# A change to a kernel

A Trainium2 kernel in Tile for eight cores. Each change is traced through the code before it is run; then its result is given, and at the end why.

## The inputs

From the reference program:

~~~python
D_MODEL = 1024
BATCH = 1
SEQ = 1024
DEPTH = 2
NSA_HEADS = 8
NSA_KV_GROUPS = 2
NSA_HPG = NSA_HEADS // NSA_KV_GROUPS
NSA_HEAD_DIM = 64
NSA_WIDTH = NSA_HEADS * NSA_HEAD_DIM
NSA_KV_WIDTH = NSA_KV_GROUPS * NSA_HEAD_DIM
NSA_N_KV = 6
CMP_BLOCK = 32
CMP_STRIDE = 16
SEL_BLOCK = 64
SEL_TOP_N = 16
WINDOW = 512
NSA_QBLOCK = 64
POOL_WINDOWS = (2, 4, 8, 16)
POOL_GROUPS = len(POOL_WINDOWS)
POOL_WIDTH = D_MODEL - NSA_WIDTH
POOL_GROUP_DIM = POOL_WIDTH // POOL_GROUPS
A_IN = NSA_WIDTH + NSA_N_KV * NSA_KV_WIDTH + 3 * NSA_HEADS + POOL_WIDTH
GLA_HEADS = 4
GLA_KEY_WIDTH = D_MODEL // 2
GLA_VAL_WIDTH = D_MODEL
GLA_DK = GLA_KEY_WIDTH // GLA_HEADS
GLA_DV = GLA_VAL_WIDTH // GLA_HEADS
GLA_GATE_RANK = 16
GLA_TAU = 16.0
GLA_CHUNK = 64
C_IN = 2 * GLA_KEY_WIDTH + 2 * GLA_VAL_WIDTH + GLA_GATE_RANK
D_FF = 4 * D_MODEL
N_EVEN = (DEPTH + 1) // 2
N_ODD = DEPTH // 2
ALPHA = (2 * DEPTH) ** 0.25
BETA = (8 * DEPTH) ** -0.25
LN_EPS = 1e-5
MASK_VALUE = -1e30
def setup_float32(seed: int = 0) -> dict:
    key = jax.random.key(0)
    ks = jax.random.split(key, 24)
    def nrm(k, shape, scale):
        return jax.random.normal(k, shape, jnp.float32) * scale
    DH = NSA_HEAD_DIM
    return {
        "x": nrm(ks[0], (BATCH, SEQ, D_MODEL), 1.0),
        "a_w_in": nrm(ks[1], (N_EVEN, D_MODEL, A_IN), D_MODEL ** -0.5),
        "a_cmp_pos": nrm(ks[2], (N_EVEN, 2, CMP_BLOCK, DH), 0.1),
        "a_cmp_w1": nrm(ks[3], (N_EVEN, 2, CMP_BLOCK * DH, DH), (CMP_BLOCK * DH) ** -0.5),
        "a_cmp_b1": nrm(ks[4], (N_EVEN, 2, DH), 0.02),
        "a_cmp_w2": nrm(ks[5], (N_EVEN, 2, DH, DH), DH ** -0.5),
        "a_pool_w": nrm(ks[6], (N_EVEN, POOL_GROUPS, POOL_GROUP_DIM, POOL_GROUP_DIM), POOL_GROUP_DIM ** -0.5),
        "a_pool_scale": 1.0 + nrm(ks[7], (N_EVEN, POOL_WIDTH), 0.1),
        "a_w_out": nrm(ks[8], (N_EVEN, D_MODEL, D_MODEL), BETA * D_MODEL ** -0.5),
        "c_w_in": nrm(ks[9], (N_ODD, D_MODEL, C_IN), D_MODEL ** -0.5),
        "c_gate_w2": nrm(ks[10], (N_ODD, GLA_GATE_RANK, GLA_KEY_WIDTH), GLA_GATE_RANK ** -0.5),
        "c_gate_b": nrm(ks[11], (N_ODD, GLA_KEY_WIDTH), 0.1),
        "c_norm_g": 1.0 + nrm(ks[12], (N_ODD, GLA_DV), 0.1),
        "c_w_out": nrm(ks[13], (N_ODD, D_MODEL, D_MODEL), BETA * D_MODEL ** -0.5),
        "ln1_g": 1.0 + nrm(ks[14], (DEPTH, D_MODEL), 0.05),
        "ln1_b": nrm(ks[15], (DEPTH, D_MODEL), 0.02),
        "ln2_g": 1.0 + nrm(ks[16], (DEPTH, D_MODEL), 0.05),
        "ln2_b": nrm(ks[17], (DEPTH, D_MODEL), 0.02),
        "mlp_w1": nrm(ks[18], (DEPTH, D_MODEL, D_FF), D_MODEL ** -0.5),
        "mlp_w2": nrm(ks[19], (DEPTH, D_FF, D_MODEL), BETA * D_FF ** -0.5),
    }
def setup_float32(seed=0):
    import zlib
    import numpy as np
    out = dict(_drawn_inputs(seed))
    spreads = {}
    factors = {'a_cmp_pos': 8.0, 'a_cmp_b1': 24.772, 'c_gate_b': 5.588, 'c_norm_g': 2.812}
    for name, (base, spread) in spreads.items():
        noise = np.random.default_rng([zlib.crc32(name.encode()), seed]).standard_normal(out[name].shape)
        drawn = base * np.exp(spread * noise) if base else spread * noise
        out[name] = __import__('jax').numpy.asarray(drawn.astype(out[name].dtype))
    for name, factor in factors.items():
        out[name] = (out[name] * factor).astype(out[name].dtype)
    return out
def setup_inputs():
    return {k: jnp.asarray(v).astype(jnp.bfloat16) for k, v in setup_float32(0).items()}
~~~

## The kernel

This version passes the check below. Parts that the changes do not touch are left out, as marked.

~~~python
import numpy as np
import ml_dtypes
import concourse.bass as bass
from concourse import mybir
from concourse.libnrt import PhysicalAddress, get_dma_mask_from_physical, logical_to_physical_core_id
ACT = mybir.ActivationFunctionType
OP = mybir.AluOpType
AX = mybir.AxisListType
BF = mybir.dt.bfloat16
F32 = mybir.dt.float32
NEG = -1e30
ALPHA = 4.0 ** 0.25
EPS = 1e-5
NR2 = 5
POOLW = (2, 4, 8, 16)
G8 = [list(range(8))]
def input_shard_spec():
    return {
        "a_pool_w": (None, ("core_a", "core_b"), None, "hbm"),
        "a_pool_scale": (None, ("core_a", "core_b", "hbm")),
        "mlp_w1": (None, None, "hbm"),
        "mlp_w2": (None, "hbm", None),
    }
def _consts():
    i = np.arange(128)
    eye = np.eye(128)
    cmask = np.where(i[None, :] <= i[:, None], 0.0, NEG)
    wmask = np.where(i[None, :] > i[:, None], 0.0, NEG)
# ... lines 29 to 32 left out
    cmn = cm[:, :64].reshape(8, 128, 64).transpose(1, 0, 2).reshape(128, 512)
    big = np.concatenate([eye, cmask, cmask.T, wmask, wmask.T, cmn, cm.T], axis=1)
    bands = np.zeros((4, 128, 3, 128))
    for g, w in enumerate(POOLW):
        d = i[None, :] - i[:, None]
        bands[g, :, 0] = np.where((d + 128) < w, 1.0 / w, 0.0)
        inw = (d >= 0) & (d < w)
        bands[g, :, 1] = np.where(inw, 1.0 / w, 0.0) - eye
        bands[g, :, 2] = np.where(inw, 1.0 / np.minimum(i[None, :] + 1, w), 0.0) - eye
    bf = ml_dtypes.bfloat16
    same = (i[:, None] // 64) == (i[None, :] // 64)
# ... lines 44 to 48 left out
def kernel(tc, ins, outs):
# ... lines 50 to 55 left out
    V, S, T, P = nc.vector, nc.scalar, nc.tensor, nc.gpsimd
# ... lines 57 to 59 left out
    E = mybir.EngineType
    S.preload_act_table_set("natural_log_exp_and_others")
    with tc.sbuf_pool(name="ps_", bufs=1) as cst, \
# ... lines 63 to 67 left out
        def bank(dt=F32):
            if dt == BF:
                return psb.tile([128, 1024], BF, name="bank", tag="bank")
            return psb.tile([128, 512], F32, name="bank", tag="bank")
        def wide():
            return psw.tile([128, 1024], F32, name="wide", tag="wide")
        def warm(n, src):
            junk = bank()
            for _ in range(n):
                T.matmul(junk[:], src[:, 0:128], src[:, 0:512], start=True, stop=True)
        def exchange(dst, src, **kw):
            with tc.collective(replica_groups=G8, shared_outs=[dst], sems=1) as cc:
                (recv,) = cc.sems
                inc = cc.remote_dma_broadcast_einops(dst, src, remote_sem=recv, **kw)
                cc.wait_inc(recv, inc, acquire=[dst])
                return cc.last_trigger
        def swap_with_neighbour(pairs):
            with tc.collective(replica_groups=G8, shared_outs=[d[:] for d, _ in pairs], sems=2) as cc:
# ... lines 86 to 88 left out
                for arm in tc.SwitchCoreId([E.Pool]):
                    dest = logical_to_physical_core_id(arm.logical ^ 1, arm.node_id_4, trn_type="TRN2")
                    mask = get_dma_mask_from_physical(int(arm) % 128, dest)
                    counts.add(bin(mask).count("1"))
                    for d, s_ in pairs:
                        cc.remote_dma(d[:], s_[:], remote_sem=recv,
# ... lines 95 to 102 left out
        wkv = asb.tile([128, 8, 640], BF, name="wkv")
        wq = asb.tile([128, 8, 512], BF, name="wq")
        wgu = asb.tile([128, 8, 664], BF, name="wgu")
        msk = asb.tile([128, 2176], BF, name="msk")
        big = cst.tile([128, 128], BF, name="big")
        wz = asb.tile([128, 512], BF, name="wz")
        V.memset(wz[:], 0.0)
        warm(9, wz)
        xown = cst.tile([128, 1024], BF, name="xown")
# ... lines 112 to 118 left out
        pos = asb.tile([32, 2, 64], BF, name="pos")
        nc.sync.dma_start(out=pos[:], in_=ins["a_cmp_pos"][0].rearrange("j s d -> s j d"))
        nc.sync.dma_start(out=wgu[:, :, 408:664], in_=wr[:, :, 1560:1816])
        sA = asb.tile([128, 8, 384], BF, name="sA")
        rA = asb.tile([128, 8, 384], BF, name="rA")
        P.memset(rA[64:128, :, 0:256], 1.0)
        P.memset(rA[64:128, :, 256:384], 0.0)
        sB = asb.tile([128, 8, 392], BF, name="sB")
        rB = asb.tile([128, 8, 392], BF, name="rB")
# ... lines 128 to 130 left out
        wb = asb.tile([128, 32, 128], BF, name="wb")
        P.memset(wb[0:64, :, 64:128], 0.0)
        P.memset(wb[64:128, :, 0:64], 0.0)
        eye = big[:]
        cmask = msk[:, 128:256]
        cmaskT = msk[:, 256:384]
# ... lines 137 to 140 left out
        forty = cst.tile([128, 1], F32, name="forty")
        V.memset(forty[:], 40.0)
        vt = cst.tile([68, 128], BF, name="vt")
        V.memset(vt[:], 0.0)
        bsc = asb.tile([128, 2], BF, name="bsc")
        cw2 = asb.tile([128, 128], BF, name="cw2")
        P.memset(cw2[:], 0.0)
        bands = asb.tile([128, 3, 128], BF, name="bands")
        pw = asb.tile([128, 128], BF, name="pw")
        P.memset(pw[:, 0:64], 0.0)
        fc = cst.tile([128, 384], BF, name="fc")
        cwa = cst.tile([128, 8, 16], BF, name="cwa")
        cwin = ins["c_w_in"][0].rearrange("(k p) c -> p k c", p=128)
        gw2 = cst.tile([128, 512], BF, name="gw2")
        P.memset(gw2[:], 0.0)
        def first_loads():
            i = nc.sync.dma_start(out=wgu[:, :, 0:408], in_=wr[:, :, 1152:1560])
            tc.add_manual_dep(i.ins, ready.ins.name, sync_dep, reason="exchange first")
            for j in range(2):
                js = slice(j * 64, (j + 1) * 64)
                i = nc.sync.dma_start(out=wb[js, :, js], in_=ins["a_cmp_w1"][0, j].rearrange("(s d) o -> d s o", d=64))
                tc.add_manual_dep(i.ins, ready.ins.name, sync_dep, reason="exchange first")
            nc.sync.dma_start(out=bsc[:, 0:1], in_=ins["a_cmp_b1"][0].rearrange("j (o e) -> (j o) e", e=1))
            nc.sync.dma_start(out=bsc[64:128, 1:2], in_=ins["a_pool_scale"][0].rearrange("(o e) -> o e", e=1))
        def second_loads():
            res = [
                nc.sync.dma_start(out=bands[:].rearrange("p a b -> p (a b)"),
                                  in_=bands_d[bass.ds(pid // 2 * 128, 128), :]),
                nc.sync.dma_start(out=pw[:, 64:128], in_=ins["a_pool_w"][0, 0]),
            ]
            for j in range(2):
                js = slice(j * 64, (j + 1) * 64)
                res.append(nc.sync.dma_start(out=cw2[js, js], in_=ins["a_cmp_w2"][0, j]))
            res.append(nc.sync.dma_start(out=msk[:, 640:2176], in_=big_d[:, 640:2176]))
            for i in res:
                tc.add_manual_dep(i.ins, ready.ins.name, sync_dep, reason="exchange first")
        def late_loads():
            for n, nm in enumerate(("ln1_g", "ln1_b", "ln2_g", "ln2_b")):
                nc.sync.dma_start(out=vt[n * 16:(n + 1) * 16, :],
                                  in_=ins[nm][:, :].rearrange("i (k p) -> (i k) p", p=128))
            nc.sync.dma_start(out=vt[66:68, :],
                              in_=ins["c_norm_g"][:, :].rearrange("a (k p) -> (a k) p", p=128))
            nc.sync.dma_start(out=fc[:], in_=f_d[:, :])
            nc.sync.dma_start(out=cwa[:], in_=cwin[:, :, 3072:3088])
            nc.sync.dma_start(out=gw2[0:16, :], in_=ins["c_gate_w2"][0])
            nc.sync.dma_start(out=gw2[16:17, :], in_=ins["c_gate_b"][:, :])
        post = cst.tile([1, 2], F32, name="post")
        V.memset(post[:], 0.0)
        epst = cst.tile([128, 2], F32, name="epst")
        V.memset(epst[:, 0:1], EPS / ALPHA ** 2)
        V.memset(epst[:, 1:2], EPS)
        xoT = asb.tile([128, 8, 128], BF, name="xoT")
        for n in range(2):
            xps = bank(BF)
            for k in range(4):
                T.transpose(xps[:, k * 128:(k + 1) * 128], xown[:, n * 512 + k * 128:n * 512 + (k + 1) * 128], eye)
            (V.tensor_copy if n else S.copy)(xoT[:, n * 4:n * 4 + 4, :],
                                             xps[:, 0:512].rearrange("p (k t) -> p k t", k=4))
        def projT(w, cols):
            p = bank()
            for m, c0 in enumerate(cols):
                for k in range(8):
                    T.matmul(p[:, m * 128:(m + 1) * 128], w[:, k, c0:c0 + 128], xoT[:, k, :],
                             start=(k == 0), stop=(k == 7))
            return p
        def dup(eng, out, src, shape):
            src = src.unsqueeze(1).to_broadcast(shape)
            (eng.copy if eng is S else eng.tensor_copy)(out, src)
        def load_keys(n, eng):
            kvp = projT(wkv, (256 + 256 * n,))
            for g in range(2):
                dup(eng, sA[0:64, g * 4:g * 4 + 4, n * 128:n * 128 + 128], kvp[g * 64:(g + 1) * 64, 0:128], [64, 4, 128])
        def load_queries(n, eng):
            qp = projT(wq, (256 * n, 256 * n + 128))
            q2 = qp[:, 0:256].rearrange("p (m t) -> p m t", m=2)
            for e in range(2):
                o, i_ = sA[0:64, 4 * n + e:4 * n + 4:2, 256:384], q2[e * 64:(e + 1) * 64]
                if eng is S:
                    res = S.mul(o, i_, 0.125)
                else:
                    res = V.tensor_scalar(o, i_, 0.125, None, op0=OP.mult)
            return res
        def put_values(eng, c0, src):
            for g in range(2):
                dup(eng, sB[:, g * 4:g * 4 + 4, c0:c0 + 64], src[:, g * 64:g * 64 + 64], [128, 4, 64])
        def load_values(eng):
            vp = bank()
            for k in range(8):
                T.matmul(vp[:, 0:128], xoT[:, k, :], wkv[:, k, 384:512], start=(k == 0), stop=(k == 7))
            put_values(eng, 128, vp)
        def load_cmp(eng):
            kvp = projT(wkv, (0, 128))
            for m, lo in enumerate((0, 64)):
                for g in range(2):
                    dup(eng, sB[lo:lo + 64, g * 4:g * 4 + 4, 0:128],
                        kvp[g * 64:(g + 1) * 64, m * 128:(m + 1) * 128], [64, 4, 128])
        done = {}
        def load_pool(n, eng):
            upj = bank()
            c0, w = (0, 408) if n == 0 else (408, 256)
            for k in range(8):
                if k == 4:
                    yield
                T.matmul(upj[:, 0:w], xoT[:, k, :], wgu[:, k, c0:c0 + w], start=(k == 0), stop=(k == 7))
            if n == 0:
                S.copy(sB[:, :, 386:389], upj[:, 128:152].rearrange("p (s e) -> p s e", s=8))
                put_values(S, 193, upj)
            u4 = upj[:, w - 256:w].rearrange("p (g c) -> p g c", g=2)
            done["sB"] = (eng.copy if eng is S else eng.tensor_copy)(
                sB[:, n * 4:n * 4 + 4, 258:386].rearrange("p (g e) c -> p g e c", g=2),
                u4.unsqueeze(2).to_broadcast([128, 2, 2, 128]))
# ... lines 252 to 254 left out
        def rdma(dst, src):
            i = nc.sync.dma_start(out=dst, in_=src)
            n = len(rd)
            if gate[1] > 0:
                gate[1] -= 1
                tc.add_manual_dep(i.ins, gate[0].ins.name, sync_dep, reason="exchange first")
            if n >= 3:
                tc.add_manual_dep(i.ins, rd[n - 3].ins.name, sync_dep, reason="few loads in flight")
            rd.append(i)
        pools = [ring] * 10
        taken = [0]
        def slot():
            p = pools[taken[0] % len(pools)]
            taken[0] += 1
            return p.tile([128, 4096], BF, name="rw", tag="rw")
        def rload(k, src):
            t = slot()
            v = t[:].rearrange("p (k c) -> p k c", k=k)
            for n in range(2):
                ks = slice(n * k // 2, (n + 1) * k // 2)
                rdma(v[:, ks], src[:, ks])
            return v
        aw = ins["a_w_out"][0]
        def load_wo():
            res = []
            for n in range(2):
                cs = slice(n * 512, (n + 1) * 512)
                v = slot()[:].rearrange("p (k c) -> p k c", k=8)
                rdma(v[0:64], aw[0:512, cs].rearrange("(r p) c -> p r c", p=64))
                rdma(v[64:128], aw[512:1024, cs].rearrange("(r p) c -> p r c", p=64))
                res.append(v)
            return res
        def load_mlp(l, cs):
            w1 = ins["mlp_w1"][l].rearrange("(k p) c -> p k c", p=128)
            w2 = ins["mlp_w2"][l].rearrange("(m k p) c -> m p k c", p=128, k=4)
            res = []
            for c in cs:
                if c < 4:
                    res.append(rload(8, w1[:, :, c * 512:(c + 1) * 512]))
                else:
                    res.append(rload(4, w2[c - 4]))
            return res
        def load_cw(n):
            return rload(8, cwin[:, :, n * 512:(n + 1) * 512])
        posT = asb.tile([128, 32], BF, name="posT")
        bias1 = asb.tile([128, 1], F32, name="bias1")
        psc = asb.tile([128, 1], F32, name="psc")
        def conv_bias():
            cp2 = bank()
            for s in range(32):
                if s == 16:
                    yield
                T.matmul(cp2[:, 0:1], wb[:, s, :], posT[:, s:s + 1], start=(s == 0), stop=(s == 31))
            yield
            V.tensor_tensor(bias1[:], cp2[:, 0:1], bsc[:, 0:1], op=OP.add)
            P.tensor_scalar(psc[64:128], bsc[64:128, 1:2], 1.0 / ALPHA, None, op0=OP.mult)
            yield
        vT = cst.tile([128, 68], F32, name="vT")
        vTa = cst.tile([128, 68], F32, name="vTa")
        def vectors():
            vps = bank(BF)
            T.transpose(vps[:, 0:68], vt[:], eye[0:68, 0:68])
            V.tensor_copy(vT[:], vps[:, 0:68])
            V.tensor_scalar(vTa[:], vT[:], 1.0 / ALPHA, None, op0=OP.mult)
        qd = asb.tile([128, 3, 8, 128], BF, name="qd")
        nm = asb.tile([128, 3, 8], F32, name="nm")
        def row_max(i):
            qz = rA[:, i, 256:384]
            groups = [(0, 1)] if i < 4 else [(0,), (1,)]
            for bs in groups:
                sn = wide()
                for n, b in enumerate(bs):
                    j0 = 0 if b == 0 else max(0, i - 4)
                    nt = i - j0 + 1
                    for t0 in range(0, nt, 4):
# ... lines 330 to 332 left out
                        T.matmul(o, qz, rA[:, j0 + t0:j0 + t1, b * 128:b * 128 + 128],
                                 start=True, stop=not (far or t1 == nt))
                        if far:
                            T.matmul(o[:, 0:128], eye, wmask, start=False, stop=True)
                        if t1 == nt:
                            T.matmul(o[:, (t1 - t0 - 1) * 128:(t1 - t0) * 128], eye, cmask, start=False, stop=True)
                if len(bs) == 2:
                    V.tensor_reduce(nm[:, 0:2, i], sn[:].rearrange("p (b c) -> p b c", b=2)[:, :, 0:nt * 128],
# ... lines 341 to 344 left out
        def max_diag(g, engines):
            cs = slice(g * 2, g * 2 + 2)
            for h in range(2):
                hs = slice(h * 64, h * 64 + 64)
                engines[h].tensor_tensor(
                    qd[64:128, 0:2, cs, hs], eye[hs, hs].unsqueeze(1).unsqueeze(1).to_broadcast([64, 2, 2, 64]),
                    nm[hs, 0:2, cs].unsqueeze(3).to_broadcast([64, 2, 2, 64]), op=OP.mult)
        def max_cmp_diag():
            for c in (1, 0):
                for h in range(2):
                    hs, cs = slice(h * 64, h * 64 + 64), slice(c * 4, c * 4 + 4)
                    (V if c else P).tensor_tensor(
                        qd[64:128, 2, cs, hs], eye[hs, hs].unsqueeze(1).to_broadcast([64, 4, 64]),
                        nm[hs, 2, cs].unsqueeze(2).to_broadcast([64, 4, 64]), op=OP.mult)
        gates = asb.tile([128, 8, 3], F32, name="gates")
        gel = asb.tile([128, 128], BF, name="gel")
        P.memset(gel[:], 0.0)
        kC = asb.tile([128, 128], BF, name="kC")
        P.memset(kC[64:128, :], 1.0)
        vc = asb.tile([128, 65], BF, name="vc")
        P.memset(vc[:, 64:65], 1.0)
        h1 = asb.tile([128, 64], F32, name="h1")
        h2 = asb.tile([128, 64], F32, name="h2")
        def gate_values():
            P.tensor_scalar(gates[:], rB[:, :, 386:389], -1.0, 40.0, op0=OP.mult, op1=OP.min)
            S.activation(gates[:], gates[:], ACT.Exp)
            P.tensor_scalar(gates[:], gates[:], 1.0, None, op0=OP.add)
        def compress():
            cp = bank()
# ... lines 374 to 398 left out
        feat = asb.tile([128, 8, 128], BF, name="feat")
        featf = feat[:].rearrange("p s t -> p (s t)")
        rT = asb.tile([128, 1024], BF, name="rT")
        def pooled(n):
            p = bank()
            for tt in range(4):
                t = n * 4 + tt
                o = p[:, tt * 128:(tt + 1) * 128]
                if t > 0:
                    T.matmul(o, rB[:, t - 1, 258:386], bands[:, 0, :], start=True, stop=False)
                T.matmul(o, rB[:, t, 258:386], bands[:, 2 if t == 0 else 1, :], start=(t == 0), stop=True)
            (S.copy if n else V.tensor_copy)(rT[:, n * 512:(n + 1) * 512], p[:])
        def pooled_out(n):
            py = bank()
            T.matmul(py[:], pw[:], rT[:, n * 512:(n + 1) * 512], start=True, stop=True)
            fo = featf[64:128, n * 512:(n + 1) * 512]
            if n:
                V.tensor_scalar(fo, py[64:128, :], psc[64:128], None, op0=OP.mult)
            else:
                S.mul(fo, py[64:128, :], psc[64:128])
        def cmp_max():
            sc = bank()
            for i in range(8):
                o = sc[:, i * 64:(i + 1) * 64]
                T.matmul(o, rA[:, i, 256:384], kC[:, 0:64], start=True, stop=False)
                T.matmul(o, eye, cmn[:, i, :], start=False, stop=True)
            V.tensor_reduce(nm[:, 2, :], sc[:].rearrange("p (i c) -> p i c", i=8), axis=AX.X, op=OP.max, negate=True)
            V.tensor_scalar(nm[:, 2, :], nm[:, 2, :], 1e29, None, op0=OP.min)
        ob = [asb.tile([128, 3, 2, 128], BF, name="ob%d" % g_) for g_ in range(4)]
# ... lines 428 to 431 left out
        def scores(g):
# ... lines 433 to 441 left out
            while todo:
# ... lines 443 to 458 left out
                pt = asb.tile([128, 512], BF, name="pt", tag="pt", bufs=20)
# ... lines 460 to 464 left out
        def cmp_scores():
            for c in (1, 0):
                st = bank()
                T.matmul(st[:], kC[:], qd[:, 2, c * 4:c * 4 + 4, :], start=True, stop=False)
                T.matmul(st[:], eye, cmt[:, c * 512:c * 512 + 512], start=False, stop=True)
                pt = asb.tile([128, 512], BF, name="ptc%d" % c)
                S.activation(pt[:], st[:], ACT.Exp)
                for m in range(4):
                    pts[(2, 0, c * 4 + m)] = pt[:, m * 128:(m + 1) * 128]
                yield
# ... lines 475 to 490 left out
        def normalize(gs, lo, hi):
            co = asb.tile([128, 2, 3, 2], F32, name="co", bufs=2)
            nb = hi - lo
            for n, g in enumerate(gs):
                V.scalar_tensor_tensor(co[:, n, 0:nb], os_[g][:, lo:hi, :, 64], 1e-30,
                                       gates[:, 2 * g:2 * g + 2, lo:hi].rearrange("p i e -> p e i"),
                                       op0=OP.max, op1=OP.mult)
            V.reciprocal(co[:, :, 0:nb], co[:, :, 0:nb])
            for n, g in enumerate(gs):
                V.tensor_tensor(ob[g][:, lo:hi, :, 0:64], os_[g][:, lo:hi, :, 0:64],
                                co[:, n, 0:nb].unsqueeze(3).to_broadcast([128, nb, 2, 64]), op=OP.mult)
        def flip(gs, eng):
            ops = bank()
            for n, g in enumerate(gs):
                for m in range(2):
                    for b in range(3):
                        T.matmul(ops[:, (2 * n + m) * 128:(2 * n + m + 1) * 128], ob[g][:, b, m, :], eye,
                                 start=(b == 0), stop=(b == 2))
            w = len(gs) * 256
            dst = featf[0:64, gs[0] * 256:gs[0] * 256 + w]
            if eng is S:
                S.mul(dst, ops[0:64, 0:w], 1.0 / ALPHA)
            else:
                V.tensor_scalar(dst, ops[0:64, 0:w], 1.0 / ALPHA, None, op0=OP.mult)
        with tc.manual_schedule(engines={E.PE, E.Activation, E.DVE, E.Pool}):
            warm(3, wz)
# ... lines 517 to 524 left out
            pps = bank(BF)
            T.transpose(pps[:, 0:32], pos[:].rearrange("s j d -> s (j d)"), eye[0:32, 0:32])
            V.tensor_copy(posT[:], pps[:, 0:32])
            cmpr = compress()
            rm = {i: row_max(i) for i in range(8)}
            sc = {g_: scores(g_) for g_ in range(4)}
            def take(g_, n=1):
                for _ in range(n):
                    next(sc[g_], None)
# ... lines 534 to 620 left out
        fr = sb.tile([128, 8, 128], BF, name="fr")
# ... lines 622 to 626 left out
        def pair():
            return [psx.tile([128, 512], F32, name="half", tag="half") for _ in range(2)]
        PARTS = ((0, 512), (512, 768), (768, 1024))
        def thirds(last):
            return pair() + [last()]
        def one():
            return psx.tile([128, 512], F32, name="half", tag="half")
        negs = sb.tile([128, 128], BF, name="negs")
        V.memset(negs[:], -1.0)
        ENGINES = {E.PE, E.Activation, E.DVE, E.Pool}
        def layer_norm_stats(y, raw, fill=0, add=None):
            st6 = sb.tile([128, 4, 6], F32, name="st6", bufs=2)
            if add is not None:
                V.tensor_tensor(raw[:, 0:512], y[0][:], add[:, 0:512], op=OP.add)
            for n in range(2):
                V.bn_stats(st6[:, n, :], (y[0] if add is None else raw)[:, n * 256:n * 256 + 256])
            if add is None:
                S.copy(raw[:, 0:512], y[0][:])
                V.bn_stats(st6[:, 2, :], y[1][:, 0:256])
                S.copy(raw[:, 512:768], y[1][:, 0:256])
            else:
                V.tensor_tensor(raw[:, 512:768], y[1][:, 0:256], add[:, 512:768], op=OP.add)
                V.bn_stats(st6[:, 2, :], raw[:, 512:768])
            if fill:
                warm(fill, raw)
            V.bn_stats(st6[:, 3, :], y[2][:, 0:256])
            mv = sb.tile([128, 2], F32, name="mv", bufs=2)
            V.bn_aggr(mv[:], st6[:].rearrange("p a b -> p (a b)"))
            rstd = sb.tile([128, 1], F32, name="rstd", bufs=2)
            S.activation(rstd[:], mv[:, 1:2], ACT.Ln, bias=epst[:, 0:1])
            S.activation(rstd[:], rstd[:], ACT.Exp, scale=-0.5)
            return rstd, mv
        def norm_T(y, gcol, bcol, fill, add=None):
            with tc.manual_schedule(engines=ENGINES):
                return norm_T_(y, gcol, bcol, fill, add)
        def norm_T_(y, gcol, bcol, fill, add):
            raw = sb.tile([128, 1024], BF, name="raw", bufs=2)
            rstd, mv = layer_norm_stats(y, raw, fill, add)
            dm = sb.tile([128, 128], BF, name="dm", bufs=2)
            dr_ = sb.tile([128, 128], BF, name="dr_", bufs=2)
            V.tensor_scalar(dm[:], negs[:], mv[:, 0:1], None, op0=OP.mult)
            V.tensor_copy(raw[:, 768:1024], y[2][:, 0:256])
            V.tensor_scalar(dr_[:], eye, rstd[:], None, op0=OP.mult)
            xn = sb.tile([128, 8, 128], BF, name="xn", bufs=2)
            for k0, nk in ((0, 2), (2, 2), (4, 2), (6, 2)):
                p = bank()
                for k in range(nk):
                    T.matmul(p[:, k * 128:(k + 1) * 128], raw[:, (k0 + k) * 128:(k0 + k + 1) * 128], dr_[:],
                             start=(k == 0), stop=False)
                T.matmul(p[:, 0:nk * 128].rearrange("p (k t) -> p k t", k=nk), dm[:],
                         dr_[:].unsqueeze(1).to_broadcast([128, nk, 128]), start=False, stop=True)
                for kk in range(nk):
                    k = k0 + kk
                    src = p[:, kk * 128:(kk + 1) * 128]
                    if k0 % 4:
                        S.activation(xn[:, k, :], src, ACT.Identity,
                                     bias=vT[:, bcol + k:bcol + k + 1], scale=vT[:, gcol + k:gcol + k + 1])
                    else:
                        V.tensor_scalar(xn[:, k, :], src, vT[:, gcol + k:gcol + k + 1],
                                        vT[:, bcol + k:bcol + k + 1], op0=OP.mult, op1=OP.add)
            return xn, (raw, rstd, mv)
        def res_T(y, xn):
            for k in range(8):
                m, c = (0, k) if k < 4 else (1 + (k - 4) // 2, k % 2)
                T.matmul(y[m][:, c * 128:c * 128 + 128], xn[:, k, :], eye, start=(c == 0), stop=False)
        def load_affine(l):
            res = []
            for nm in ("ln1_g", "ln1_b"):
                t = mb.tile([128, 1024], BF, name=nm, bufs=1)
                rdma(t[:], ins[nm][l:l + 1, :].to_broadcast([128, 1024]))
                res.append(t)
            return res
        def mlp(xn, w, parts, affine):
            raw, rstd, mv = parts
            xp = mb.tile([128, 8, 128], BF, name="xp", bufs=2)
            swap_with_neighbour([(xp, xn)])
            hs = {}
            def up(who, c):
                p = bank()
# ... lines 706 to 716 left out
                rl = mb.tile([128, 512], BF, name="rl", bufs=2)
                S.activation(rl[:], p[:], ACT.Relu, scale=ALPHA ** -0.5)
                h = mb.tile([128, 4, 128], BF, name="h", bufs=8)
                hs[who, c] = h
                return V.tensor_tensor(h[:].rearrange("p a b -> p (a b)"), rl[:], rl[:], op=OP.mult)
            def down(out, who, lo, hi, stop=True):
                for c in range(4):
                    for k in range(4):
                        T.matmul(out, hs[who, c][:, k, :], w[4 + c][:, k, lo:hi],
                                 start=(c == 0 and k == 0), stop=(stop and c == 3 and k == 3))
            ups = [up(who, c) for who in range(2) for c in range(4)]
            nmr = mb.tile([128, 1], F32, name="nmr", bufs=2)
            i = V.tensor_scalar(nmr[:], mv[:, 0:1], rstd[:], -1.0, op0=OP.mult, op1=OP.mult)
            tc.add_manual_dep(i.ins, ups[1].ins.name, sync_dep, reason="after the first hidden units")
            xt = mb.tile([128, 1024], F32, name="xt")
            for n in range(2):
                c = slice(n * 512, n * 512 + 512)
                S.activation(xt[:, c], raw[:, c], ACT.Identity, bias=nmr[:], scale=rstd[:])
                V.tensor_tensor(xt[:, c], xt[:, c], affine[0][:, c], op=OP.mult)
                V.tensor_tensor(xt[:, c], xt[:, c], affine[1][:, c], op=OP.add)
            y = thirds(bank)
            yp = pair()
            mine = [mb.tile([128, 512], BF, name="mine%d" % n) for n in range(2)]
            theirs = [mb.tile([128, 512], BF, name="theirs%d" % n) for n in range(2)]
            for n in range(2):
                down(yp[n][:], 1, n * 512, n * 512 + 512)
                (V.tensor_copy if n else S.copy)(mine[n][:], yp[n][:])
            swap_with_neighbour([(theirs[0], mine[0]), (theirs[1], mine[1])])
            last = mb.tile([128, 256], BF, name="last")
            V.tensor_tensor(xt[:, 0:512], xt[:, 0:512], theirs[0][:], op=OP.add)
            V.tensor_tensor(xt[:, 512:768], xt[:, 512:768], theirs[1][:, 0:256], op=OP.add)
            V.tensor_tensor(last[:], xt[:, 768:1024], theirs[1][:, 256:512], op=OP.add)
            for m, (lo, hi) in enumerate(PARTS):
                down(y[m][:, 0:hi - lo], 0, lo, hi, stop=(m < 2))
            T.matmul(y[2][:, 0:256], eye, last[:], start=False, stop=True)
            return y, xt
        y = thirds(one)
        for m, (lo, hi) in enumerate(PARTS):
            o = y[m][:, 0:hi - lo]
            T.matmul(o, eye, xown[:, lo:hi], start=True, stop=False)
            for k in range(8):
                T.matmul(o, fr[:, k, :], wo[lo // 512][:, k, lo % 512:lo % 512 + hi - lo], start=False, stop=(k == 7))
# ... lines 759 to 776 left out
        with tc.sbuf_pool(name="csb", bufs=1) as cb, \
                tc.manual_schedule(engines={E.PE, E.Activation, E.DVE, E.Pool}):
            order = (0, 2, 1, 3, 4, 6, 5, 7)
            def proj_N(w, out, ks=order):
                for k in ks:
                    T.matmul(out, x2[:, k, :], w(k), start=(k == order[0]), stop=(k == order[-1]))
            def proj_T(w, out):
                for h in range(4):
                    for k in range(8):
                        T.matmul(out[:, h * 128:(h + 1) * 128], w[:, k, h * 128:(h + 1) * 128], x2[:, k, :],
                                 start=(k == 0), stop=(k == 7))
            halves = [slice(0, 256), slice(256, 512)]
            aT = cb.tile([128, 128], BF, name="aT")
            P.memset(aT[:], 1.0)
            us = cb.tile([128, 8, 132], BF, name="us")
            P.memset(us[:, :, 130:132], 0.0)
            pf = cb.tile([128, 8, 128], BF, name="pf")
# ... lines 794 to 804 left out
            za = cb.tile([128, 512], F32, name="za", tag="z0")
            zm = cb.tile([128, 512], F32, name="zm", tag="z1")
            zs = [cb.tile([128, 512], BF, name="zs%d" % n) for n in range(2)]
            for c in halves:
                V.tensor_scalar(za[:, c], z[:, c], -1.0, 40.0, op0=OP.mult, op1=OP.min)
                S.activation(za[:, c], za[:, c], ACT.Exp)
            for c in halves:
                S.activation(za[:, c], za[:, c], ACT.Ln, bias=1.0)
                V.scalar_tensor_tensor(zm[:, c], z[:, c], -1.0, za[:, c], op0=OP.mult, op1=OP.max)
                S.copy(zs[0][:, c], zm[:, c])
            for c in halves:
                V.tensor_tensor(zs[1][:, c], zm[:, c], zs[0][:, c], op=OP.subtract)
            vps = pair()
            vb = [cb.tile([128, 512], BF, name="vb%d" % n) for n in range(2)]
            proj_N(lambda k: cv[0][:, k, :], vps[0][:])
            proj_N(lambda k: cv[1][:, k, :], vps[1][:], order[:3])
            S.copy(vb[0][:], vps[0][:])
            e3p = [bank(), bank()]
            for n, c in enumerate(halves):
# ... lines 824 to 826 left out
            for h in range(4):
                hc = slice(h * 128, (h + 1) * 128)
                for m in range(2):
                    T.matmul(bp[:, hc], zs[m][:, hc], fc[:, 0:128], start=(m == 0), stop=(m == 1))
            bp4 = bp[:].rearrange("p (h t) -> p h t", h=4)
            e3 = cb.tile([128, 512], F32, name="e3")
            khat = cb.tile([128, 512], BF, name="khat")
            for n, c in enumerate(halves):
                S.activation(e3[:, c], e3p[n][:, 0:256], ACT.Exp)
                V.tensor_tensor(khat[:, c], kp[:, c], e3[:, c], op=OP.mult)
            d2 = cb.tile([128, 4, 2], F32, name="d2")
            S.activation(d2[:], bp4[:, :, 63:128:64], ACT.Exp)
            dd = cb.tile([128, 4], F32, name="dd")
            V.tensor_tensor(dd[:], d2[:, :, 0], d2[:, :, 1], op=OP.mult)
# ... lines 841 to 847 left out
            def outer(h):
                b, c0 = places[h]
                T.matmul(up_[b][:, c0:c0 + 256], khat[:, h * 128:(h + 1) * 128],
                         vb[h // 2][:, h % 2 * 256:h % 2 * 256 + 256], start=True, stop=True)
            outer(0)
            outer(1)
            V.tensor_copy(us[:, 0:4, 0:128], up_[0][:].rearrange("p (s e) -> p s e", s=4))
            proj_N(lambda k: cv[1][:, k, :], vps[1][:], order[5:])
            rps = pair()
            proj_N(lambda k: cr[0][:, k, :], rps[0][:], order[:3])
            for n, c in enumerate(halves):
                S.copy(vb[1][:, c], vps[1][:, c])
                outer(2 + n)
                (S.copy if n else V.tensor_copy)(us[:, 4 + 2 * n:6 + 2 * n, 0:128],
                                                 up_[1 + n][:, 0:256].rearrange("p (s e) -> p s e", s=2))
            ur = cb.tile([128, 8, 132], BF, name="ur")
            trg = exchange(ur[:], us[:], rearrange="R p S f -> S p R f")
            def proj_kq(n):
                p = bank()
                kq.append(p[:].rearrange("p (m e t) -> p m e t", m=2, e=2))
                for m, w in enumerate((ck, cq)):
                    for e in range(2):
                        h = 2 * n + e
                        for k in range(8):
                            T.matmul(p[:, m * 256 + e * 128:m * 256 + e * 128 + 128], w[:, k, h * 128:(h + 1) * 128],
                                     x2[:, k, :], start=(k == 0), stop=(k == 7))
                    yield
            kq = []
            proj_N(lambda k: cr[0][:, k, :], rps[0][:], order[3:])
            for _ in proj_kq(0):
                pass
            kq1 = proj_kq(1)
            proj_N(lambda k: cr[1][:, k, :], rps[1][:])
            e1 = cb.tile([128, 4, 128], F32, name="e1")
            e2 = cb.tile([128, 4, 128], F32, name="e2")
            S.activation(e2[:], bp4, ACT.Exp, scale=-1.0)
            S.activation(e1[:], bp4, ACT.Exp)
            e1c = cb.tile([128, 4, 128], F32, name="e1c")
            e2c = cb.tile([128, 4, 128], F32, name="e2c")
# ... lines 887 to 892 left out
            sr = [cb.tile([128, 512], F32, name="sr%d" % n, tag="z%d" % n) for n in range(2)]
            srb = [cb.tile([128, 512], BF, name="srb%d" % n) for n in range(2)]
            def gate_ops():
                for n in range(2):
                    S.activation(sr[n][:], rps[n][:], ACT.Relu, bias=forty[:])
                    yield
                    S.activation(sr[n][:], sr[n][:], ACT.Exp, bias=forty[:], scale=-1.0)
                    yield
                    S.activation(sr[n][:], sr[n][:], ACT.Ln, bias=1.0)
                    yield
                    S.activation(sr[n][:], sr[n][:], ACT.Exp, scale=-1.0)
                    yield
            gops = gate_ops()
            dr = cb.tile([128, 8], F32, name="dr")
            V.tensor_tensor(dr[:], ur[:, :, 128], ur[:, :, 129], op=OP.add)
            S.copy(pf[:, 1, :], ur[:, 0, 0:128])
            next(gops)
            run = ur[:, 0, 0:128]
            for r in range(1, 7):
                nxt = cb.tile([128, 128], F32, name="nxt", bufs=7) if r < 6 else pf[:, 7, :]
                V.scalar_tensor_tensor(nxt[:], run, dr[:, r:r + 1], ur[:, r, 0:128], op0=OP.mult, op1=OP.add)
                if r < 6:
                    S.copy(pf[:, r + 1, :], nxt[:])
                    if r == 2:
                        next(gops)
                    run = nxt[:]
            st_ = cb.tile([128, 8, 128], BF, name="st_")
# ... lines 920 to 925 left out
            kk = cb.tile([128, 4, 192], BF, name="kk")
            qq = cb.tile([128, 4, 192], BF, name="qq")
            att = cb.tile([128, 4, 128], BF, name="att")
            ss = cb.tile([128, 4], F32, name="ss")
            sq = cb.tile([128, 256], F32, name="sq", bufs=2)
            rst = cb.tile([128, 4], F32, name="rst")
            on = [cb.tile([128, 512], BF, name="on%d" % n) for n in range(2)]
            dg = [cb.tile([128, 128], BF, name="dg%d" % h) for h in range(4)]
            onT = cb.tile([128, 8, 128], BF, name="onT")
            op_ = [None, None]
            def weigh_k(n):
                hs = slice(2 * n, 2 * n + 2)
                kt = kq[n][:, 0]
                V.tensor_tensor(kk[:, hs, 64:192], kt, e2c[:, hs], op=OP.mult)
                V.tensor_tensor(kk[:, hs, 0:64], kt[:, :, 0:64], e2[:, hs, 0:64], op=OP.mult)
            def weigh_q(n):
                hs = slice(2 * n, 2 * n + 2)
                qt = kq[n][:, 1]
                V.scalar_tensor_tensor(qq[:, hs, 0:128], qt, qk, e1c[:, hs], op0=OP.mult, op1=OP.mult)
                V.scalar_tensor_tensor(qq[:, hs, 128:192], qt[:, :, 64:128], qk, e1[:, hs, 64:128],
                                       op0=OP.mult, op1=OP.mult)
            def gate_out(n):
                V.tensor_tensor(srb[n][:], rps[n][:], sr[n][:], op=OP.mult)
            def mix(n):
                hs = slice(2 * n, 2 * n + 2)
                atp = bank()
                at4 = atp[:, 0:256].rearrange("p (h t) -> p h t", h=2)
                for e in range(2):
                    h = 2 * n + e
                    T.matmul(at4[:, e, 0:64], kk[:, h, 0:128], qq[:, h, 0:64], start=True, stop=True)
                    T.matmul(at4[:, e, 64:128], kk[:, h, 64:192], qq[:, h, 128:192], start=True, stop=True)
                V.tensor_tensor(att[:, hs], at4, fc[:, 256:384].unsqueeze(1).to_broadcast([128, 2, 128]), op=OP.mult)
            def out(n):
                op_[n] = bank()
                for e in range(2):
                    h = 2 * n + e
                    T.matmul(op_[n][:, e * 256:e * 256 + 256], qq[:, h, 0:128],
                             stf[:, h * 256:(h + 1) * 256], start=(e == 0), stop=False)
                for e in range(2):
                    h = 2 * n + e
                    T.matmul(op_[n][:, e * 256:e * 256 + 256], att[:, h, :],
                             vb[n][:, e * 256:e * 256 + 256], start=False, stop=(e == 1))
            def rms(n):
                hs = slice(2 * n, 2 * n + 2)
                for h in range(2 * n, 2 * n + 2):
                    S.activation(sq[:], op_[n][:, h % 2 * 256:h % 2 * 256 + 256], ACT.Square, accum_out=ss[:, h:h + 1])
                S.activation(rst[:, hs], ss[:, hs], ACT.Ln, bias=epst[:, 1:2], scale=1.0 / 256)
                S.activation(rst[:, hs], rst[:, hs], ACT.Exp, scale=-0.5)
            def gated(n):
                V.tensor_tensor(on[n][:], op_[n][:], srb[n][:], op=OP.mult)
            def diag(n):
                for h in range(2 * n, 2 * n + 2):
                    V.tensor_scalar(dg[h][:], eye, rst[:, h:h + 1], None, op0=OP.mult)
            def turn(n):
                for e in range(2):
                    p = bank()
                    for m in range(2):
                        k = 2 * m + e
                        T.matmul(p[:, m * 128:(m + 1) * 128], on[n][:, k * 128:(k + 1) * 128], dg[n * 2 + m][:],
                                 start=True, stop=True)
                    src = p[:, 0:256].rearrange("p (k t) -> p k t", k=2)
                    dst = onT[:, 4 * n + e:4 * n + 4:2, :]
                    if e:
                        S.mul(dst, src, vTa[:, 66 + e:67 + e])
                    else:
                        V.tensor_scalar(dst, src, vTa[:, 66 + e:67 + e], None, op0=OP.mult)
            def project(n, m):
                lo, hi = PARTS[m]
                for k in (0, 2, 1, 3):
                    T.matmul(y[m][:, 0:hi - lo], onT[:, 4 * n + k, :],
                             cwo[lo // 512][:, 4 * n + k, lo % 512:lo % 512 + hi - lo],
                             start=False, stop=(n == 1 and k == 3))
            weigh_k(0)
            weigh_q(0)
            mix(0)
            for _ in gops:
                pass
            gate_out(0)
            y = thirds(one)
            next(kq1)
            weigh_k(1)
            out(0)
            gated(0)
            rms(0)
            next(kq1)
            gate_out(1)
            weigh_q(1)
            res_T(y, x2)
            diag(0)
            mix(1)
            turn(0)
            out(1)
            rms(1)
            project(0, 0)
            gated(1)
            diag(1)
            project(0, 1)
            turn(1)
            project(0, 2)
            for m in range(3):
                project(1, m)
        x3, parts = norm_T(y, 8, 24, 4)
        with tc.sbuf_pool(name="fsb", bufs=1) as fb:
            gB = fb.tile([128, 1024], BF, name="gB")
            bB = fb.tile([128, 1024], BF, name="bB")
            nc.sync.dma_start(out=gB[:], in_=ins["ln2_g"][1:2, :].to_broadcast([128, 1024]))
            nc.sync.dma_start(out=bB[:], in_=ins["ln2_b"][1:2, :].to_broadcast([128, 1024]))
            pieces = [(c, c + 256) for c in range(0, 1024, 256)]
            oa = [fb.tile([128, 8, hi - lo], BF, name="oa%d" % n) for n, (lo, hi) in enumerate(pieces)]
            for o in oa:
                P.memset(o[:], 0.0)
            y, xt = mlp(x3, mlp1, parts, affine1)
            ow = [fb.tile([128, hi - lo], BF, name="ow%d" % n) for n, (lo, hi) in enumerate(pieces)]
            of = [fb.tile([128, 256], F32, name="of%d" % m) for m in range(2)]
            xh = fb.tile([128, 512], BF, name="xh")
            nmr = fb.tile([128, 1], F32, name="nmr")
            with tc.manual_schedule(engines=ENGINES):
                rstd, mv = layer_norm_stats(y, xt, 0, xt)
                for m in range(2):
                    cs = slice(m * 256, m * 256 + 256)
                    V.scalar_tensor_tensor(of[m][:], xt[:, cs], mv[:, 0:1], gB[:, cs], op0=OP.subtract, op1=OP.mult)
                S.mul(nmr[:], rstd[:], mv[:, 0:1])
                S.mul(nmr[:], nmr[:], -1.0)
                for m in range(2):
                    S.activation(xh[:, m * 256:m * 256 + 256], y[2][:, 0:256] if m else xt[:, 512:768], ACT.Identity,
                                 bias=nmr[:], scale=rstd[:])
                    V.scalar_tensor_tensor(ow[m][:], of[m][:], rstd[:], bB[:, m * 256:m * 256 + 256],
                                           op0=OP.mult, op1=OP.add)
                for m in range(2):
                    cs, xc = slice(512 + m * 256, 768 + m * 256), slice(m * 256, m * 256 + 256)
                    V.tensor_tensor(xh[:, xc], xh[:, xc], gB[:, cs], op=OP.mult)
                    V.tensor_tensor(ow[2 + m][:], xh[:, xc], bB[:, cs], op=OP.add)
            outv = outs[0][0].rearrange("(r p) f -> p r f", p=128)
            for n, (lo, hi) in enumerate(pieces):
                (nc.sync if n % 2 else nc.scalar).dma_start(out=outv[:, 0, lo:hi], in_=ow[n][:])
# ... lines 1061 to 1084 left out
~~~

## The check

Each version is built for the chip and then run in the instruction-level simulator with its race detector on. The run must end, and the outputs must be finite and agree with the reference within bounds. A version can fail by a data race, a semaphore race, a deadlock, NaN or inf, wrong values, a read of memory that it has not written, or a refusal by the build. The simulator fills memory that was never written with NaN and refuses most reads of bytes that still belong to an earlier tile. Tile gives a tile its slot at its first write; tiles of one tag take their slots in the order in which the code first writes them, while other ready work may be reordered; a deadlock over slots is found when the kernel is built.

## Change 1, to the kernel above

~~~diff
--- before.py
+++ after.py
@@ -186,9 +186,6 @@
             nc.sync.dma_start(out=gw2[16:17, :], in_=ins["c_gate_b"][:, :])
         post = cst.tile([1, 2], F32, name="post")
         V.memset(post[:], 0.0)
-        epst = cst.tile([128, 2], F32, name="epst")
-        V.memset(epst[:, 0:1], EPS / ALPHA ** 2)
-        V.memset(epst[:, 1:2], EPS)
         xoT = asb.tile([128, 8, 128], BF, name="xoT")
         for n in range(2):
             xps = bank(BF)
@@ -653,8 +650,7 @@
             mv = sb.tile([128, 2], F32, name="mv", bufs=2)
             V.bn_aggr(mv[:], st6[:].rearrange("p a b -> p (a b)"))
             rstd = sb.tile([128, 1], F32, name="rstd", bufs=2)
-            S.activation(rstd[:], mv[:, 1:2], ACT.Ln, bias=epst[:, 0:1])
-            S.activation(rstd[:], rstd[:], ACT.Exp, scale=-0.5)
+            P.tensor_scalar(rstd[:], mv[:, 1:2], EPS / ALPHA ** 2, -0.5, op0=OP.add, op1=OP.pow)
             return rstd, mv
         def norm_T(y, gcol, bcol, fill, add=None):
             with tc.manual_schedule(engines=ENGINES):
@@ -664,8 +660,8 @@
             rstd, mv = layer_norm_stats(y, raw, fill, add)
             dm = sb.tile([128, 128], BF, name="dm", bufs=2)
             dr_ = sb.tile([128, 128], BF, name="dr_", bufs=2)
+            S.copy(raw[:, 768:1024], y[2][:, 0:256])
             V.tensor_scalar(dm[:], negs[:], mv[:, 0:1], None, op0=OP.mult)
-            V.tensor_copy(raw[:, 768:1024], y[2][:, 0:256])
             V.tensor_scalar(dr_[:], eye, rstd[:], None, op0=OP.mult)
             xn = sb.tile([128, 8, 128], BF, name="xn", bufs=2)
             for k0, nk in ((0, 2), (2, 2), (4, 2), (6, 2)):
@@ -969,13 +965,13 @@
                 hs = slice(2 * n, 2 * n + 2)
                 for h in range(2 * n, 2 * n + 2):
                     S.activation(sq[:], op_[n][:, h % 2 * 256:h % 2 * 256 + 256], ACT.Square, accum_out=ss[:, h:h + 1])
-                S.activation(rst[:, hs], ss[:, hs], ACT.Ln, bias=epst[:, 1:2], scale=1.0 / 256)
-                S.activation(rst[:, hs], rst[:, hs], ACT.Exp, scale=-0.5)
             def gated(n):
                 V.tensor_tensor(on[n][:], op_[n][:], srb[n][:], op=OP.mult)
             def diag(n):
+                hs = slice(2 * n, 2 * n + 2)
+                P.tensor_scalar(rst[:, hs], ss[:, hs], 256 * EPS, -0.5, op0=OP.add, op1=OP.pow)
                 for h in range(2 * n, 2 * n + 2):
-                    V.tensor_scalar(dg[h][:], eye, rst[:, h:h + 1], None, op0=OP.mult)
+                    V.tensor_scalar(dg[h][:], eye, rst[:, h:h + 1], 16.0, op0=OP.mult, op1=OP.mult)
             def turn(n):
                 for e in range(2):
                     p = bank()
@@ -1041,11 +1037,10 @@
             nmr = fb.tile([128, 1], F32, name="nmr")
             with tc.manual_schedule(engines=ENGINES):
                 rstd, mv = layer_norm_stats(y, xt, 0, xt)
+                P.tensor_scalar(nmr[:], mv[:, 0:1], rstd[:], -1.0, op0=OP.mult, op1=OP.mult)
                 for m in range(2):
                     cs = slice(m * 256, m * 256 + 256)
                     V.scalar_tensor_tensor(of[m][:], xt[:, cs], mv[:, 0:1], gB[:, cs], op0=OP.subtract, op1=OP.mult)
-                S.mul(nmr[:], rstd[:], mv[:, 0:1])
-                S.mul(nmr[:], nmr[:], -1.0)
                 for m in range(2):
                     S.activation(xh[:, m * 256:m * 256 + 256], y[2][:, 0:256] if m else xt[:, 512:768], ACT.Identity,
                                  bias=nmr[:], scale=rstd[:])
~~~

### Trace

1. The diff, hunk by hunk.
 - Hunk 1 deletes `epst`, a `[128, 2]` F32 tile in pool `cst`, and its two memsets.
 - Hunk 2, `layer_norm_stats`: Ln and Exp on ScalarE become one `P.tensor_scalar(rstd[:], mv[:, 1:2], EPS / ALPHA ** 2, -0.5, op0=OP.add, op1=OP.pow)`.
 - Hunk 3, `norm_T_`: the copy of `y[2][:, 0:256]` into `raw[:, 768:1024]` moves from VectorE to ScalarE, one line up.
 - Hunk 4, `rms` and `diag`: the Ln/Exp pair on `ss` goes; `diag` gains a GpSimd add/pow into `rst[:, hs]`, and `dg[h]` gains a factor 16.0.
 - Hunk 5, the final norm: `nmr` comes from one GpSimd instruction instead of two `S.mul`.
 - No semaphore, pool tag, `bufs` count or tile shape is altered.

2. Does anything still read `epst`? Its printed readers are `bias=epst[:, 0:1]` in `layer_norm_stats` and `bias=epst[:, 1:2]` in `rms`, both deleted. The other printed biases are `forty`, `nmr`, `vT` columns and the constant 1.0. Lines 759 to 776 and 1061 to 1084 are left out and are not guessed at. `cst` only shrinks, by 8 bytes of data per partition before padding.

3. Is the new `rstd` the same number? The old pair was exp(-0.5 * ln(var + EPS/ALPHA²)). The new one adds EPS/ALPHA² (ALPHA is 4^0.25, so ALPHA² is 2 and the addend is 5e-6) and raises to -0.5. Both give (var + 5e-6)^-0.5. `mv[:, 1:2]` is the variance from `bn_aggr`, so the base is positive and pow yields no NaN. The final call, `layer_norm_stats(y, xt, 0, xt)`, used the same column 0 of `epst`, so its epsilon matches too.

4. Is the operand placement legal for GpSimd? The Trainium skill's PSUM page says GpSimd can neither read nor write PSUM. Here `mv` and `rstd` are `sb.tile` F32, `ss` and `rst` are `cb.tile` F32, and the last `nmr` is `fb.tile` F32: all in SBUF. No new Pool line touches `y`, `op_` or a bank. `P.tensor_scalar` with two immediates already appears as `op0=OP.mult, op1=OP.min` in `gate_values`. The `pow` op is new among the printed lines, and the Trainium skill does not say which ALU ops GpSimd's tensor_scalar has. This is a remaining risk, not a finding.

5. Who writes `rstd` before each read? `V.bn_aggr(mv[:])` precedes the Pool op, which is the sole writer. Readers follow in code: `V.tensor_scalar(dr_[:], eye, rstd[:], ...)`, the `nmr` op and `xt` activation in `mlp`, and the final `P.tensor_scalar(nmr...)`, `S.activation(xh...)` and `V.scalar_tensor_tensor(ow...)`. These are tracked tile accesses, so Tile orders each across engines. `rstd` has `bufs=2`: a third norm's Pool write takes the first's slot. That norm's readers, including `mlp`'s `S.activation(xt...)`, precede the third norm's input data, so the wait for the slot is met.

6. Can the moved copy break `raw` or `y[2]`? In `layer_norm_stats` with `add is None`, ScalarE writes `raw` 0 to 512 and 512 to 768, and VectorE runs `bn_stats(st6[:, 3, :], y[2][:, 0:256])`. Then comes `S.copy(raw[:, 768:1024], y[2][:, 0:256])`. Together these write all 1024 columns before the matmuls on `raw[:, (k0 + k) * 128:...]`; the last group, k 6 and 7, reads 768 to 1024. `warm(fill, raw)` reads only columns 0 to 512 and sits earlier.

7. Do ScalarE and VectorE now meet in the bank of `y[2]`? The PSUM page warns that two different engines in one bank × quadrant collide even when both only read. The readers of `y[2]` are `bn_stats` on VectorE and then the ScalarE copy. Tile serialises any same-bank pair of two engines within a tensor, so the copy waits for `bn_stats`. The later `bn_aggr`, Pool pow, `dm` and `dr_` touch no PSUM. That closes the collision.

8. Can the new queue position form a cycle in the manual schedule? ScalarE order is copy, copy, copy of `y[2]`, then the `xn` activations. The third copy needs the finished `y[2]` and `bn_stats`. Neither depends on a later ScalarE instruction: PE finishes `y[2]` before the norm, and VectorE's `bn_stats` needs only `y[2]`. VectorE waits on Pool for `rstd` at `dr_`, while Pool waits only on `bn_aggr`, which is earlier in VectorE's order. The `bank()` order of first writes is unchanged: junk, then the four `p`. No cycle.

9. Scaling in `diag`. The old `rst` was (ss/256 + EPS)^-0.5. The new one is (ss + 256·EPS)^-0.5. Since ss/256 + EPS equals (ss + 256·EPS)/256, the old value is 16 times the new. `V.tensor_scalar(dg[h][:], eye, rst[:, h:h + 1], 16.0, op0=OP.mult, op1=OP.mult)` restores exactly that factor. A pointer scalar followed by an immediate is a form already used for `nmr` in `mlp`. `rst`'s only printed reader is `dg`, so no reader gets the unscaled value.

10. Indices and order in `diag`. For n=0 `hs` is 0:2 and h is 0, 1; for n=1 `hs` is 2:4 and h is 2, 3. `rms(0)` writes `ss[:, 0:1]` and `ss[:, 1:2]` through `accum_out`; `diag(0)` comes after `res_T(y, x2)`, so both columns are written by then. `rms(1)` precedes `gated(1)` and `diag(1)` likewise. `rst[:, 0:2]` and `[:, 2:4]` are disjoint, and each is written before its `dg` reads.

11. Do these Pool operations stall behind the collective? `trg = exchange(...)` lies earlier in the code. The Pool work in `diag(0)` comes long after it, and VectorE has already consumed `ur` for `dr`, so the exchange cannot depend on `diag`. The core's next printed neighbour exchange, in `mlp`, needs `xn`, hence the norm's `rstd` from Pool. In the final block, both `mlp` swaps precede the last norm's Pool work, which feeds no swap. No Pool instruction waits on a later Pool instruction.

12. Final `nmr`. `P.tensor_scalar(nmr[:], mv[:, 0:1], rstd[:], -1.0, op0=OP.mult, op1=OP.mult)` gives -(mean · rstd), as the two `S.mul` did. The GPSIMD page warns that consecutive Pool instructions are no barrier between Q7 cores: a read of another core's partitions may be stale. Here `rstd` is read partition by partition, on the partitions the same core wrote, and Tile tracks the tile access besides. The consumer `S.activation(xh...)` follows it in code. Moving it above the `of` loop is harmless, since `of` reads only `xt`, `mv` and `gB`.

13. Numerics elsewhere. ScalarE still runs Exp, Ln, Relu, Square and Identity; no new activation function appears. The pow results stay F32 and enter `dr_` and `dg` with the same BF rounding as before, `dg` after an exact power-of-two scale.

14. Weighing. Algebra, writers, bank order and slot order all close. The riskiest new access is the GpSimd pow writing `rstd`, read next by VectorE for `dr_`. Its ordering is closed by `V.bn_aggr(mv[:], ...)` before it and the tracked read `V.tensor_scalar(dr_[:], eye, rstd[:], ...)` after it. What stays open is whether the build accepts `pow` on GpSimd, with a small remainder for a hidden `epst` reader. The forecast is a pass.

Verdict before the run: it passes the check (chance of passing: 86 in 100).

### Result

The version was refused by the build.

~~~text
AssertionError: tensor_scalar on nc.gpsimd: op0=add and op1=pow must each be one of bypass, add, subtract, mult, max, min, is_equal, is_gt, is_ge, is_le, is_lt, the Pool engine's TENSOR_SCALAR op set (neuron-cc: NCC_IXCG966 "Instruction engine check failed (Pool)"; a bit-vector op pair is a Vector-engine-only form there, NCC_IBIR766). not_equal and the bit-vector ops run on nc.vector.tensor_scalar; divide, pow, mod and abs_max on neither engine's tensor_scalar
~~~

## Why change 1 failed

Another version passed the same check. Against the failing version (the hunks that bear on the fault; 5 others are left out):

~~~diff
--- before.py
+++ after.py
@@ -186,6 +186,9 @@
             nc.sync.dma_start(out=gw2[16:17, :], in_=ins["c_gate_b"][:, :])
         post = cst.tile([1, 2], F32, name="post")
         V.memset(post[:], 0.0)
+        epst = cst.tile([128, 2], F32, name="epst")
+        V.memset(epst[:, 0:1], EPS / ALPHA ** 2)
+        V.memset(epst[:, 1:2], EPS)
         xoT = asb.tile([128, 8, 128], BF, name="xoT")
         for n in range(2):
             xps = bank(BF)
@@ -650,7 +653,8 @@
             mv = sb.tile([128, 2], F32, name="mv", bufs=2)
             V.bn_aggr(mv[:], st6[:].rearrange("p a b -> p (a b)"))
             rstd = sb.tile([128, 1], F32, name="rstd", bufs=2)
-            P.tensor_scalar(rstd[:], mv[:, 1:2], EPS / ALPHA ** 2, -0.5, op0=OP.add, op1=OP.pow)
+            S.activation(rstd[:], mv[:, 1:2], ACT.Ln, bias=epst[:, 0:1])
+            S.activation(rstd[:], rstd[:], ACT.Exp, scale=-0.5)
             return rstd, mv
         def norm_T(y, gcol, bcol, fill, add=None):
             with tc.manual_schedule(engines=ENGINES):
@@ -965,13 +972,13 @@
                 hs = slice(2 * n, 2 * n + 2)
                 for h in range(2 * n, 2 * n + 2):
                     S.activation(sq[:], op_[n][:, h % 2 * 256:h % 2 * 256 + 256], ACT.Square, accum_out=ss[:, h:h + 1])
+                S.activation(rst[:, hs], ss[:, hs], ACT.Ln, bias=epst[:, 1:2], scale=1.0 / 256)
+                S.activation(rst[:, hs], rst[:, hs], ACT.Exp, scale=-0.5)
             def gated(n):
                 V.tensor_tensor(on[n][:], op_[n][:], srb[n][:], op=OP.mult)
             def diag(n):
-                hs = slice(2 * n, 2 * n + 2)
-                P.tensor_scalar(rst[:, hs], ss[:, hs], 256 * EPS, -0.5, op0=OP.add, op1=OP.pow)
                 for h in range(2 * n, 2 * n + 2):
-                    V.tensor_scalar(dg[h][:], eye, rst[:, h:h + 1], 16.0, op0=OP.mult, op1=OP.mult)
+                    V.tensor_scalar(dg[h][:], eye, rst[:, h:h + 1], None, op0=OP.mult)
             def turn(n):
                 for e in range(2):
                     p = bank()
~~~

The rule comes from the message: on `nc.gpsimd`, both ops of a `tensor_scalar` must be among bypass, add, subtract, mult, max, min and five comparisons (is_equal, is_gt, is_ge, is_le, is_lt). The message adds that pow runs on neither engine's `tensor_scalar`.

The change put a pair of add and pow on Pool in two places: `P.tensor_scalar(rstd[:], mv[:, 1:2], EPS / ALPHA ** 2, -0.5, op0=OP.add, op1=OP.pow)` in `layer_norm_stats`, and `P.tensor_scalar(rst[:, hs], ss[:, hs], 256 * EPS, -0.5, op0=OP.add, op1=OP.pow)` in `diag`. op0 is legal in both; op1 is not. The message names only the op pair, which both lines share. The one in `layer_norm_stats` is likely the first traced, since `norm_T` is needed before `diag`. The changed `nmr` line uses mult and mult, which the list allows.

The repair deletes both pow lines and restores `ACT.Ln` with a bias followed by `ACT.Exp` with `scale=-0.5`, together with `epst`, which supplies the biases. That computes the same inverse root with ScalarE functions, so it removes the cause rather than silencing the check. Restoring the old `dg` factor goes with it, because the 16.0 only compensated for the unscaled `ss`.

On a chip. The build refuses this version, so no program exists and nothing reaches a chip.

The trace in hindsight. Step 4 stopped short, and step 14 drew the false forecast from it. Step 4 noted that "The `pow` op is new among the printed lines", then set it aside as "a remaining risk, not a finding". Memory placement was tested with care, but the op itself was left unsettled. The precedent cited, `op0=OP.mult, op1=OP.min` in `gate_values`, supports the form with two immediates and shows only mult and min on Pool. The printed Pool calls in the passing kernel use mult, min and add in `tensor_scalar`. Every printed inverse root goes through `ACT.Ln` and `ACT.Exp`, even for a `[128, 1]` column. That was at most a weak hint that `tensor_scalar` offers no power; only knowledge of the builder's rule decides it. Step 14 named the doubt correctly but ranked it far too low.

Steps 3 and 9, on the algebra and the factor 16, hold on paper; not run, as the build stopped first. Step 13's remark about pow results presupposed a program that was never built.

To carry over. When a change moves arithmetic to another engine's `tensor_scalar`, check each of op0 and op1 against that engine's own op set, as well as where the operands live. A call with other ops on that engine does not show that a new op is accepted.
